# A change to a kernel

A Trainium2 kernel in raw Bass. Each change is traced through the code before it is run; then its result is given, and at the end why.

## The inputs

From the reference program:

~~~python
D_MODEL = 1024
BATCH = 1
SEQ = 512
DEPTH = 1
DEC_BATCH = 8
DEC_SEQ = 4
PAST_LEN = 2048
PAGE_SIZE = 128
N_META = 16
MLA_HEADS = 8
QK_NOPE = 64
QK_ROPE = 32
V_DIM = 64
Q_RANK = 256
KV_RANK = 128
ROPE_THETA = 10000.0
Q_BLOCK = 128
SM_SCALE = (QK_NOPE + QK_ROPE) ** -0.5
ML_HEADS = 4
ML_DH = 128
ML_W = ML_HEADS * ML_DH
CHUNK = 64
MLA_W = MLA_HEADS * V_DIM
MIX_W = MLA_W + ML_W
O_CQ = 0
O_CKV = O_CQ + Q_RANK
O_KR = O_CKV + KV_RANK
O_MQ = O_KR + QK_ROPE
O_MK = O_MQ + ML_W
O_MV = O_MK + ML_W
O_MO = O_MV + ML_W
O_G = O_MO + ML_W
IN_W = O_G + 2 * ML_HEADS
PEER_HEADS = 8
N_KEYS = 128
N_EXPERTS = N_KEYS * N_KEYS
PEER_DQ = 256
PEER_TOPK = 16
PEER_BLOCK = 256
DN_ALPHA = (2.0 * DEPTH) ** 0.25
DN_BETA = (8.0 * DEPTH) ** -0.25
EPS = 1e-5
kernel_name = "hymba_mla_mlstm_peer_step"
~~~

The reference program's inputs, by name, type and shape:

~~~text
x_prompt: float32 [1, 512, 1024]
x_sample: float32 [8, 4, 1024]
cache_ckv: float32 [1, 160, 128, 128]
cache_kpe: float32 [1, 160, 128, 32]
page_table: int32 [8, 16]
state_C: float32 [1, 8, 4, 128, 128]
state_n: float32 [1, 8, 4, 128]
state_m: float32 [1, 8, 4]
meta_tokens: float32 [16, 1024]
ln_in_g: float32 [1024]
ln_in_b: float32 [1024]
w_in: float32 [1, 1024, 2472]
b_gates: float32 [1, 8]
q_norm_g: float32 [1, 256]
w_qb: float32 [1, 256, 768]
kv_norm_g: float32 [1, 128]
w_kvb: float32 [1, 128, 1024]
mh_norm_g: float32 [1, 512]
w_o: float32 [1, 1024, 1024]
ln1_g: float32 [1, 1024]
ln1_b: float32 [1, 1024]
w_pq: float32 [1, 1024, 2048]
sub_keys: float32 [1, 8, 2, 128, 128]
expert_u: float32 [1, 16384, 1024]
expert_v: float32 [1, 16384, 1024]
ln2_g: float32 [1, 1024]
ln2_b: float32 [1, 1024]
~~~

## The kernel

This version passes the check below. Parts that the changes do not touch are left out, as marked.

~~~python
import collections
from contextlib import ExitStack
import concourse.bass as bass
from concourse import mybir
ALU = mybir.AluOpType
ACT = mybir.ActivationFunctionType
F32 = mybir.dt.float32
F32R = mybir.dt.float32r
I32 = mybir.dt.int32
U32 = mybir.dt.uint32
AX = mybir.AxisListType.X
D = 1024
KD = D // 128
NS = 32
SB, SS = 8, 4
NMETA = 16
NPR = 528
NT = NS + NPR
R = (112, 128, 64, 128, 128)
T = (0, 112, 240, 304, 432)
TI = len(R)
ST = 2
S0 = T[ST]
GROUPS = ((0, 1), (2, 3, 4))
G0 = (0, 240)
GW = (240, 320)
LAST = (95, 127, 63, 127, 127)
NF = 64
NV = 32
NH, NOPE, ROPE, VD = 8, 64, 32, 64
MH, DH = 4, 128
QR, KVR = 256, 128
SM_SCALE = float((NOPE + ROPE) ** -0.5)
PAGES, PAGE = 16, 128
PH, NK, TOPK = 8, 128, 16
ALPHA = float(2.0 ** 0.25)
BIG = 1e30
SLOTS = PH * TOPK
RECORD = KVR + PAGE
# ... lines 40 to 48 left out
ITER = LATE * 3 // 2
U_QUERY = 0
U_BACK = 3
# ... lines 52 to 59 left out
HS = 24
# ... lines 61 to 65 left out
CONSTS = dict(ident=128, iota=128, ones=128, mask=sum(MASKW), lt0=R[0], ltc=128, lt2=R[ST], sl63=128, sl127=128, sl95=128,
              smask=SB * NS, lsel=NS, selb=SB, lastb=SB, pmask=1, part=1, part32=1, cos=TI * 16, sin=TI * 16)
VECS = dict(qg=QR, kvg=KVR, mhg=MH * DH, bg=2 * MH, m0=MH)
def offsets(table, at=0):
# ... lines 70 to 77 left out
LNV = HID + TI * D
FB = LNV + 2 * D
HTA = FB + 7168
HTB = HTA + KD * GW[0]
# ... lines 82 to 89 left out
XB = ZK0 + 3 * 3 * 512
# ... lines 91 to 97 left out
def build(nc, x, consts, vecs, lnin, ln1, ln2, wts, w_qb, w_uk, w_uv, sub_keys,
          eu, ev, ur, vr, cache, kpet, pages, ct0, nt0,
          o_y, o_ckv, o_kpe, o_c, o_n, o_m, o_cs, o_ns):
    with ExitStack() as ctx:
        lo = ctx.enter_context(nc.sbuf_tensor("lo", [128, BODY], F32))
        ps = ctx.enter_context(nc.psum_tensor("ps", [128, 8, 512], F32))
# ... lines 104 to 111 left out
        def view(off, *dims, rows=128, r0=0):
            n = 1
            for d in dims:
                n *= d
            assert off + n <= BODY or off >= BODY, (off, n)
            a = lo[r0:r0 + rows, off:off + n] if off < BODY else hi[r0:r0 + rows, off - BODY:off - BODY + n]
            if len(dims) == 1:
                return a
            if len(dims) == 2:
                return a.rearrange("p (a b) -> p a b", a=dims[0])
            if len(dims) == 3:
                return a.rearrange("p (a b c) -> p a b c", a=dims[0], b=dims[1])
            return a.rearrange("p (a b c d) -> p a b c d", a=dims[0], b=dims[1], c=dims[2])
# ... lines 125 to 127 left out
        ident, iota, ones = const("ident"), const("iota"), const("ones")
        smask = const("smask", SB, NS, rows=NS)
# ... lines 130 to 134 left out
        def small(*dims, rows=128):
            n = 1
            for d in dims:
                n *= d
            v = view(small_at[0], *dims, rows=rows)
            small_at[0] += n
            assert small_at[0] <= HID
            return v
        st6 = small(MH, 6)
        mv2, mvh = small(2), small(MH, 2)
        rstd, rs1, rs4 = small(TI + 1), small(1), small(MH)
        gat = small(TI, 2 * MH)
        gabs, glog = small(TI, MH), small(TI, MH)
        lf, cum, cs = small(TI, MH), small(TI, MH), small(TI, MH)
        mmab = small(TI, 2, MH)
        mpv, mprev = small(TI + 1, MH), small(TI + 1, MH)
        mml = small(2 * MH)
        wsl, dec = small(TI, MH), small(TI, MH)
        emm, am, nm = small(TI, MH), small(TI, MH), small(TI, MH)
        den, dni, rden, mx4 = small(MH), small(MH), small(MH), small(MH)
        mx1, rsum, rrec = small(3, 1), small(3, 1), small(3, 1)
        ssq = small(TI, 2)
# ... lines 157 to 163 stand in the diff
        pick = small(3, SLOTS)
        dlate = small(LATE)
        pfirst = pidx.bitcast(I32).rearrange("p b k -> p (b k)")
        hid = view(HID, TI, D)
        xq = view(XQ, D)
        lnv = view(LNV, 2, D)
        hT = [view(HTA, KD, GW[0]), view(HTB, KD, GW[1])]
        olT = [view(HTA, NH, GW[0]), view(HTB, NH, GW[1])]
        tt = view(TT0, 2, NT)
        z0 = view(Z0, TI, Z0W)
        wuk, wuv = view(WQ, 4, 128), view(WQ + 512, NH * VD)
        WQB = WQ + 1024
# ... lines 176 to 184 left out
        class Attention:
            def __init__(self, at, g):
# ... lines 187 to 203 left out
                at = max(at, XB + 2 * KD * 512 + 464) if g else min(at, HTA - 2560)
# ... lines 205 to 207 left out
                self.vws = [view(at + 1536 + 512 * m, MH, DH, rows=NS) for m in range(2)]
                norms = FB + (RING - 1) * D if g else at
# ... lines 210 to 212 left out
                self.rq = view(at + 1024, 4, NH, 16)
                self.qrc = view(at + 1536, NH, 4, ROPE, rows=NS)
                self.end = at + 2560
        att = [Attention(FB, 0), Attention(XB, 1)]
        assert att[0].end <= HTA and att[1].end <= XQ
        ct = view(HID + ST * D, MH * SB, DH)
        qs = view(WQB, SB, NH * SS)
        qrz = view(WQB + 256, SB, 4, NH * SS)
        numi = view(HTA, MH, DH, rows=NS)
        CA = PAGES * RECORD
# ... lines 223 to 234 stand in the diff
        sv = [view(LNV + n * 512, 16, TOPK) for n in (0, 1, 0, 1, 2, 2)]
        siu = [view(LNV + n * 512 + 256, 16, TOPK).bitcast(U32) for n in (0, 1, 0, 1, 2, 2)]
        tks = view(TS0, 4, NK)
        tkc = view(TS0, 8, NCAND)
# ... lines 239 to 244 left out
        CODES = HTA + 4 * GW[1]
        assert CODES + 5 * SLOTS <= HTB
# ... lines 247 to 250 left out
        ring = [view(FB + n * D, D) for n in range(RING)]
        FT = FB + RING * D
# ... lines 253 to 296 left out
        halves, quarters = view(CO["mask"][0], D), [view(CO["mask"][0] + D, D), view(CO["mask"][0] + 2 * D, D), view(HTA, D)]
        yhigh = view(HTA, 2, 512)
        assert CO["mask"][0] + 3 * D <= V_END
        def as32(ap):
            return ap.bitcast(F32)
        s = {n: sem(n) for n in (
            "zeroed x0_in x1_in x_in ident_in consts_in ln_in ln1_in ln2_in w_in0 w_in1 uk_in qb_in ct_in sk_in "
            "dve_step act_step var_ready std_ready ln_done ht_ps ht_done z_ps z_done ssq_ready rms_std tok_done tt_ps tt_done "
            "q_ps q_done rot_done qrt_ps qrt_done qrc_ready qrs_ps qs_ready ls_abs ls_log lf_ready cum_ps cs_ready "
            "mla_s mla_max mla_exp mla_p mla_tps mla_pt mla_o mla_done "
# ... lines 307 to 313 stand in the diff
            "early_in0 early_in1 es_ps ea_done eo_out0 eo_out1 u_in0 u_in1 v_in0 v_in1 g_in0 g_in1 xh_done xl_done uh_done ul_done vh_done vl_done s_ps a_done hd_done hh_done hl_done "
            "y_ps yh_done acc_in out_tok out_state out_y").split()}
        w_in = [s["w_in0"], s["w_in1"]]
        c_in, d_in = [s[f"c_in{n}"] for n in range(2)], [s[f"d_in{n}"] for n in range(2)]
# ... lines 318 to 324 left out
        NJ = TI * NH
# ... lines 326 to 379 left out
        def bc(ap, axis, n):
            return ap.unsqueeze(axis).broadcast_to(list(ap.shape[:axis]) + [n] + list(ap.shape[axis:]))
        block = ctx.enter_context(nc.Block())
        @block.sync
        def _(sp):
# ... lines 385 to 397 left out
            def tokens_out(g):
                sp.wait_ge(s["tok_done"], g + 1)
                for i in GROUPS[g]:
                    sp.dma_start(o_ckv[tile(i), :], z0[0:R[i], i, QR:QR + KVR]).then_inc(s["out_tok"], 16)
                    sp.dma_start(o_kpe[tile(i), :], z0[0:R[i], i, QR + KVR:QR + KVR + ROPE]).then_inc(s["out_tok"], 16)
            sp.dma_start(hid[:, 0, :], x[0]).then_inc(s["x0_in"], 16)
            sp.dma_start(lnv, lnin).then_inc(s["ln_in"], 16)
            sp.dma_start(ident, consts[:, 0:128]).then_inc(s["ident_in"], 16)
# ... lines 406 to 412 left out
            sp.dma_start(pfirst, pages).then_inc(s["pb_in"], 16)
# ... lines 414 to 424 left out
            sp.dma_start(held.rearrange("i p d -> p i d"), hid[:, ST:TI, :]).then_inc(s["held_io"], 16)
# ... lines 426 to 443 left out
            def load_pages(b, rows):
                for k, row in enumerate(rows):
                    sp.dma_start(cach[b % 2][:, k, :], cache[bass.ds(row, PAGE), :]).then_inc(c_in[b % 2], 16)
            sp.wait_ge(s["idx_ready"], 1)
            sp.wait_ge(s["held_io"], 16)
            load_pages(0, page_rows(0))
            tokens_out(1)
            rows = page_rows(1)
            sp.wait_ge(s["qs_ready"], 1)
            load_pages(1, rows)
            for b in range(2, SB):
                rows = page_rows(b)
                sp.wait_ge(s["sm_o"], b - 1)
                sp.wait_ge(s["sm_s"], b)
                load_pages(b, rows)
            sp.wait_ge(s["sm_done"], SB)
# ... lines 460 to 464 left out
            sp.dma_start(hid[:, ST:TI, :], held.rearrange("i p d -> p i d")).then_inc(s["held_io"], 16)
# ... lines 466 to 501 left out
            for c in range(NCH):
# ... lines 503 to 505 left out
                if c == (T[TI - 1] - S0) // CH + 1:
                    sp.wait_ge(s["oh2_done"], (T[TI - 1] - S0) // 4 + 1)
# ... lines 508 to 568 left out
        def _(pe):
# ... lines 570 to 676 left out
            def mla_turn(j):
# ... lines 678 to 682 left out
                for t in range(i + 1):
                    last = nc.tensor.transpose(ps[0:R[t], tbank(j) + t // 4, (t % 4) * r:(t % 4 + 1) * r],
                                               att[grp(i)].s[j % 3][0:r, tile(t)], ident[0:r, 0:r])
                last.then_inc(s["mla_tps"], 1)
            def mla_values(j):
                i = j // NH
# ... lines 689 to 692 left out
                for t in range(i + 1):
                    last = nc.tensor.matmul(ps[:, vbank(j), vcols(j)], z0[0:R[t], t, QR:QR + KVR], att[grp(i)].pt[0:R[t], j % 2, t * r:(t + 1) * r],
                                            start=(t == 0), stop=(t == i))
                last.then_inc(s["mla_o"], 1)
            def attention(i0, i1, samples=False):
                j0, j1 = i0 * NH, i1 * NH
                for j in range(j0, j1 + 3):
                    b, odd = divmod(j - j0, 2)
                    if j < j1:
                        mla_scores(j, j0)
                    if not samples and j in BESIDE:
# ... lines 704 to 718 stand in the diff
                        sm_values(b)
                pe.wait_ge(s["mla_done"], j1)
            def sm_scores(b):
# ... lines 722 to 762 stand in the diff
                pe.wait_ge(s["dg_ready"], i + 1)
                nc.tensor.matmul(ps[0:r, at.dg, 0:MH * r], ones[0:r, 0:r], att[g].dg[0:r, 0:MH * r], start=True, stop=True)\
                    .then_inc(s["dg_ps"], 1)
                for h in range(MH):
# ... lines 767 to 769 left out
                if i >= 1:
                    pe.wait_ge(s["cst_done"], i)
                    for h in range(MH):
                        nc.tensor.matmul(ps[0:r, at.inter, h * 128:(h + 1) * 128], mqT[g][:, h, local(i)], cst[:, h * 128:(h + 1) * 128],
                                         start=True, stop=True)
                        last = nc.tensor.matmul(ps[0:r, at.small, h:h + 1], mqT[g][:, h, local(i)], cst[:, 512 + h:513 + h],
# ... lines 776 to 780 left out
                nc.tensor.matmul(ps[:, at.small, 8:16], const(f"sl{LAST[i]}")[0:r, :], mmab[0:r, i].rearrange("p a h -> p (a h)"),
# ... lines 782 to 881 left out
            def keys(b):
# ... lines 883 to 887 left out
                if g == 0:
# ... lines 889 to 891 left out
                    nc.tensor.matmul(ps[o:o + NV, bank, 2 * NK:3 * NK], pqT[:, b % 2, NF:NF + NV], skT[:, hp, :], start=True, stop=True,
                                     tile_position=(0, o))
# ... lines 894 to 962 left out
            def down(p, n_h, first, final):
                pe.wait_ge(s["hl_done"], n_h)
                pe.wait_ge(s["vl_done"], n_h)
                for i in GROUPS[1]:
# ... lines 967 to 972 left out
                    for n, (m, a, b) in enumerate(products):
                        for half in range(2):
                            last = nc.tensor.matmul(ps[m, 2 * slot(i) + half, :], a, b[p][:, half * 512:(half + 1) * 512],
                                                    start=(first and n == 0), stop=(final and n == len(products) - 1),
                                                    skip_group_check=True)
# ... lines 978 to 1026 left out
            pe.wait_ge(s["sm_done"], SB)
# ... lines 1028 to 1052 left out
            for half in range(2):
                last = nc.tensor.matmul(ps[0:r, half, :], ident[r:2 * r, r:2 * r], yhigh[r:2 * r, half, :], start=False, stop=True,
                                        skip_group_check=True)
            last.then_inc(s["y_ps"], 1)
        @block.scalar
        def _(act):
            steps = [0]
            def step(ins):
                steps[0] += 1
                ins.then_inc(s["act_step"], 1)
                act.wait_ge(s["act_step"], steps[0])
            def copy(out, in_):
                return nc.scalar.activation(out, in_, ACT.Copy)
# ... lines 1066 to 1098 left out
            def token_copies(g):
                for i in GROUPS[g]:
# ... lines 1101 to 1105 left out
                    copy(mkT[g][:, :, local(i)], ps[:, a + 1, 0:4 * r].rearrange("p (k t) -> p k t", k=4)).then_inc(s["tt_done"], 1)
# ... lines 1107 to 1124 left out
            def forget_logs(g):
                a, b = GROUPS[g][0], GROUPS[g][-1] + 1
                act.wait_ge(s["ls_abs"], g + 1)
                step(nc.scalar.activation(glog[:, a:b], gabs[:, a:b], ACT.Exp, scale=-1.0))
                nc.scalar.activation(glog[:, a:b], glog[:, a:b], ACT.Ln, bias=1.0).then_inc(s["ls_log"], 1)
            def mla_exp(j):
                i = j // NH
                r = R[i]
                act.wait_ge(s["mla_max"], j + 1)
                p = att[grp(i)].s[j % 3][0:r, 0:MASKW[i]]
                nc.scalar.activation(p, p, ACT.Exp, bias=mx1[0:r, j % 3], scale=-1.0, accum_out=rsum[0:r, j % 3])\
                    .then_inc(s["mla_exp"], 1)
            def mla_pt(j):
                i = j // NH
# ... lines 1139 to 1141 left out
                n = min(i + 1, 4) * R[i]
                pt = att[grp(i)].pt
                last = copy(pt[:, j % 2, 0:n], ps[:, tbank(j), 0:n])
                if i == 4:
# ... lines 1146 to 1167 stand in the diff
                for h in range(MH):
                    p = att[g].w[0:r, h * r:(h + 1) * r]
                    nc.scalar.activation(p, p, ACT.Exp, bias=nm[0:r, i, h:h + 1]).then_inc(s["ml_w"], 1)
                nc.scalar.activation(emm[0:r, i, :], mmab[0:r, i, 1, :], ACT.Exp, scale=-1.0)
                nc.scalar.activation(am[0:r, i, :], am[0:r, i, :], ACT.Exp).then_inc(s["ml_w"], 1)
# ... lines 1173 to 1175 left out
                nc.scalar.activation(wsl[0:r, i, :], wsl[0:r, i, :], ACT.Exp)
                nc.scalar.activation(dec[:, i, :], dec[:, i, :], ACT.Exp).then_inc(s["ws_exp"], 1)
# ... lines 1178 to 1180 left out
                copy(att[g].pm[0:r, 0:MH * r], ps[0:r, ml_bank.wt, 0:MH * r]).then_inc(s["ml_pt"], 1)
# ... lines 1182 to 1186 left out
            def mixed(g):
                for m in range(4):
                    act.wait_ge(s["xm_ps"], MB[g] + m + 1)
                    copy(xm[g][:, m, :], ps[:, m, 0:GW[g]]).then_inc(s["xm_done"], 1)
# ... lines 1191 to 1200 left out
            def query_copy(b):
# ... lines 1202 to 1205 left out
                copy(pqT[:, b % 2, 0:GW[g]], ps[:, b % 4, 0:GW[g]]).then_inc(s["pq_done"], 1)
            def score_copy(b):
# ... lines 1208 to 1210 left out
                if g == 0:
# ... lines 1212 to 1215 left out
                    copy(sc[1][:, hp, :], ps[:, bank, NK:2 * NK]).then_inc(s["sc_done"], 1)
                else:
                    copy(scB[:, :, hp, :], ps[:, bank, 0:3 * NK].rearrange("p (i k) -> p i k", k=NK)).then_inc(s["sc_done"], 1)
# ... lines 1219 to 1226 left out
            def softmax_exp(i, nh):
                n = turn(i)
                act.wait_ge(s["tk_lin"], n + 1)
                nc.scalar.activation(ex[:, n % 2, 0:nh], cv2[n % 2][:, 0:nh], ACT.Exp).then_inc(s["tk_exp"], 1)
# ... lines 1231 to 1246 left out
            def gate_products():
# ... lines 1248 to 1251 left out
                for i in GROUPS[1]:
                    r = R[i]
                    act.wait_ge(s["tr_ps"], slot(i) + 1)
                    if i > ST:
                        act.wait_ge(s["oh1_done"], (T[i] - S0) // 4)
                        act.wait_ge(s["oh2_done"], (T[i] - S0) // 4)
                    copy(ohT[:, :, 0:r], ps[:, 6, 0:3 * r].rearrange("p (n t) -> p n t", n=3)).then_inc(s["tr_done"], 1)
# ... lines 1259 to 1270 left out
            def round_u(p, n_in, n_free):
# ... lines 1272 to 1274 left out
                copy(uh[p[1]], uraw[p[0]][:, p[1], :]).then_inc(s["uh_done"], 1)
            def round_v(p, n_in, n_free):
# ... lines 1277 to 1279 left out
                copy(vh[p[1]], vraw[p[0]][:, p[1], :]).then_inc(s["vh_done"], 1)
# ... lines 1281 to 1285 left out
            def round_hidden(p, n_hd, n_free):
# ... lines 1287 to 1289 left out
                copy(hh[p], ab[:, p, :]).then_inc(s["hh_done"], 1)
# ... lines 1291 to 1346 left out
            nc.scalar.activation(wss, wss, ACT.Exp).then_inc(s["sws_exp"], 1)
# ... lines 1348 to 1356 left out
            for b in range(HS):
# ... lines 1358 to 1365 left out
                if b == 1:
                    act.wait_ge(s["es_ps"], HS)
                    copy(xh, hT[1]).then_inc(s["xh_done"], 1)
# ... lines 1369 to 1376 left out
            copy(yhigh[r:2 * r], ps[r:2 * r, 0:2, :]).then_inc(s["yh_done"], 1)
# ... lines 1378 to 1380 left out
        def _(pool):
# ... lines 1382 to 1404 left out
            pool.wait_ge(s["idx_ready"], 1)
            pool.wait_ge(s["tk_pick"], 3)
            pool.wait_ge(s["held_io"], 16)
# ... lines 1408 to 1412 left out
            for b in range(SB):
                u_fetches(at, at + U_SAMPLE - U_BACK)
                if b + 2 < SB:
                    pool.wait_ge(s["sm_o"], b + 1)
                    pool.wait_ge(s["sm_s"], b + 2)
# ... lines 1418 to 1443 left out
        def _(dve):
            steps = [0]
            v = nc.vector
            def step(ins):
                steps[0] += 1
                ins.then_inc(s["dve_step"], 1)
                dve.wait_ge(s["dve_step"], steps[0])
# ... lines 1451 to 1461 left out
            def page_rows():
                dve.wait_ge(s["pb_in"], 16)
# ... lines 1464 to 1473 left out
                v.tensor_copy(pidx, pf).then_inc(s["idx_ready"], 1)
            def token_norms(g):
# ... lines 1476 to 1484 left out
                v.tensor_scalar(ssq[:, a:b, 1], ssq[:, a:b, 1], 1.0 / QR, 1e-6, ALU.mult, ALU.add).then_inc(s["ssq_ready"], 1)
# ... lines 1486 to 1497 left out
                for i in GROUPS[g]:
                    ckv, cq = z0[:, i, QR:QR + KVR], z0[:, i, 0:QR]
# ... lines 1500 to 1502 left out
            def rotate_queries(g):
                dve.wait_ge(s["q_done"], QB[g] + 4 + len(GROUPS[g]))
                for i in GROUPS[g]:
                    r = R[i]
                    qv = att[g].qrk[0:r, slot(i), :].rearrange("p (h r) -> p h r", h=NH)
                    a, b, rq = qv[:, :, 0:16], qv[:, :, 16:32], att[g].rq[0:r]
                    ci, si = bc(cos[0:r, i, :], 1, NH), bc(sin[0:r, i, :], 1, NH)
# ... lines 1510 to 1513 left out
                    v.tensor_tensor(a, rq[:, 0], rq[:, 1], ALU.subtract)
                    v.tensor_tensor(b, rq[:, 2], rq[:, 3], ALU.add).then_inc(s["rot_done"], 1)
                    dve.wait_ge(s["rot_done"], i + 1)
            def sample_queries():
                q0 = att[1].qrk[0:NS, 0, :].rearrange("p (h r) -> p h r", h=NH)
                for c in range(4):
# ... lines 1520 to 1533 stand in the diff
                step(v.tensor_tensor(gat[:, a:b], z0[:, a:b, QR + KVR + ROPE:Z0W], bc(const("bg"), 1, b - a), ALU.add))
                f = gat[:, a:b, MH:2 * MH]
                v.scalar_tensor_tensor(gabs[:, a:b], f, -1.0, f, ALU.mult, ALU.max).then_inc(s["ls_abs"], 1)
                step(v.tensor_scalar(lf[:, a:b], f, 0.0, None, ALU.min))
                dve.wait_ge(s["ls_log"], g + 1)
                v.tensor_tensor(lf[:, a:b], lf[:, a:b], glog[:, a:b], ALU.subtract).then_inc(s["lf_ready"], 1)
# ... lines 1540 to 1543 left out
                v.tensor_tensor(cs[:, a:b], gat[:, a:b, 0:MH], cum[:, a:b], ALU.subtract).then_inc(s["cs_ready"], 1)
                dve.wait_ge(s["cs_ready"], g + 1)
            def dot(n):
                i = int(n >= FSETS[0])
                k = n - i * FSETS[0]
                rows = hid[:, 1, :] if i else hid[:, 0, :] if n < NF else xq
                dve.wait_ge(r_in[n % RING], 16 * (n // RING + 1))
                v.tensor_tensor_reduce(ring[n % RING], ring[n % RING], rows, 1.0, 0.0, ALU.mult, ALU.add, adot[:, i, k:k + 1])\
                    .then_inc(s["f_done"], 1)
            def dots(n0, n1):
                for n in range(n0, n1):
                    dot(n)
                    if n + 1 == NF:
                        dve.wait_ge(s["f_done"], n + 1)
                        v.tensor_scalar(hid[0:NF, 0, :], hid[0:NF, 0, :], ALPHA, None, ALU.mult)
                        v.memset(hid[NF:128, 0, :], 0.0)
                    if n + 1 == NF + NV:
                        dve.wait_ge(s["f_done"], n + 1)
                        v.tensor_scalar(xq[0:NV, :], xq[0:NV, :], ALPHA, None, ALU.mult)
                        v.memset(xq[NV:2 * NV, :], 0.0)
                        v.memset(xq[2 * NV:128, :], 0.0).then_inc(s["dots_done"], 1)
# ... lines 1565 to 1568 left out
            def mla_max(j):
# ... lines 1570 to 1575 left out
                v.tensor_tensor_reduce(att[grp(i)].s[j % 3][0:r, 0:nk], src, mask(i), 1.0, 3e38, ALU.add, ALU.min, mx1[0:r, j % 3])\
                    .then_inc(s["mla_max"], 1)
            def mla_norm(j):
                i = j // NH
                r = R[i]
                dve.wait_ge(s["mla_exp"], j + 1)
                step(v.reciprocal(rrec[0:r, j % 3], rsum[0:r, j % 3]))
                p = att[grp(i)].s[j % 3][0:r, 0:MASKW[i]]
                v.tensor_scalar(p, p, rrec[0:r, j % 3], None, ALU.mult).then_inc(s["mla_p"], 1)
            def mla_copy(j):
                i, h = divmod(j, NH)
                dve.wait_ge(s["mla_o"], j + 1)
                c = NS if i == ST else 0
                v.tensor_copy(olT[grp(i)][:, h, local(i)][:, c:R[i]], ps[:, vbank(j), vcols(j)][:, c:R[i]])\
                    .then_inc(s["mla_done"], 1)
            def attention(i0, i1, samples=False, at=0, each=0):
                j0, j1 = i0 * NH, i1 * NH
                for j in range(j0, j1 + 4):
                    b, odd = divmod(j - j0, 2)
                    if j >= j0 + 4:
# ... lines 1596 to 1622 stand in the diff
                a = att[g]
                w4 = a.w[0:r, 0:MH * r].rearrange("p (h t) -> p h t", h=MH)
                if i >= 1:
                    dve.wait_ge(s["dg_ps"], i)
                v.tensor_tensor(a.dg[0:r, 0:MH * r].rearrange("p (h t) -> p h t", h=MH), bc(ident[0:r, 0:r], 1, MH),
                                bc(cs[0:r, i, :], 2, r), ALU.mult).then_inc(s["dg_ready"], 1)
                dots(at, at + each)
# ... lines 1630 to 1632 left out
                for h in range(MH):
                    ins = v.tensor_tensor_reduce(w4[:, h], ps[0:r, bank.dg, h * r:(h + 1) * r], mask(i, T[i]), 1.0, -3e38,
                                                 ALU.subtract, ALU.max, mx4[0:r, h:h + 1])
# ... lines 1636 to 1639 left out
                v.tensor_tensor(am[0:r, i, :], mprev[0:r, i, :], mmab[0:r, i, 0], ALU.subtract).then_inc(s["ml_m"], 1)
                dots(at + each, at + 2 * each)
# ... lines 1642 to 1654 left out
                v.tensor_tensor(dec[:, i, :], mpv[:, i, :], mml[:, 0:MH], ALU.subtract).then_inc(s["ws_lin"], 1)
# ... lines 1656 to 1690 left out
                v.tensor_tensor(hb, num, bc(rden[0:r], 2, DH), ALU.mult).then_inc(s["ml_h"], 1)
# ... lines 1692 to 1732 left out
            def new_states():
                dve.wait_ge(s["nst_ps"], 1)
                step(v.tensor_copy(mlast, ps[0:NS, 3, 8:8 + MH]))
                v.tensor_tensor(wss, cs[0:NS, ST, :], mlast, ALU.subtract).then_inc(s["sst_lin"], 1)
                v.tensor_tensor(sR, bc(am[0:NS, ST, :], 2, SB), bc(const("lastb", rows=NS), 1, MH), ALU.mult).then_inc(s["sst_lin"], 1)
                dve.wait_ge(s["sws_exp"], 1)
                v.tensor_tensor(wsb, bc(wss, 2, SB), bc(const("selb", rows=NS), 1, MH), ALU.mult).then_inc(s["sst_lin"], 1)
# ... lines 1740 to 1746 left out
                def state_values(b):
                    if b >= 2:
                        dve.wait_ge(s["sst_ps"], b)
                    v.tensor_tensor(att[1].vws[b % 2], zv[0:NS, 0, :].rearrange("p (h v) -> p h v", h=MH), bc(wsb[:, :, b], 2, DH),
                                    ALU.mult).then_inc(s["vwb_ready"], 1)
                state_values(0)
                for b in range(SB):
                    if b + 1 < SB:
                        state_values(b + 1)
                    dve.wait_ge(s["sst_ps"], b + 2)
                    for h in range(MH):
                        c = h * SB + b
# ... lines 1759 to 1795 stand in the diff
                    half, i = m // nt, GROUPS[g][m % nt]
                    r = R[i]
                    if m and each:
                        dots(at, at + each[m - 1])
                        at += each[m - 1]
# ... lines 1801 to 1831 left out
            def best_sums(i, rest):
# ... lines 1833 to 1845 left out
                v.tensor_tensor(cv[:, 0:nh], cv[:, 0:nh], bc(tsum[:, 0:nh], 2, TOPK), ALU.subtract).then_inc(s["tk_lin"], 1)
# ... lines 1847 to 1911 left out
            def onehots(i, g0, g1):
                for g in range(g0, min(g1, R[i] // 4)):
# ... lines 1914 to 1918 left out
                    v.tensor_tensor(oh2[q % 3].rearrange("p t (a b) -> p t a b", a=8), bc(high[:, 4 * g:4 * g + 4], 3, 16),
                                    bc(low[:, 4 * g:4 * g + 4], 2, 8), ALU.mult).then_inc(s["oh2_done"], 1)
                    v.tensor_tensor(oh1[q % 3], bc(iota, 1, 4), bc(ohT[:, 0, 4 * g:4 * g + 4], 2, NK), ALU.is_equal)\
                        .then_inc(s["oh1_done"], 1)
            def low_u(p, n):
                dve.wait_ge(s["uh_done"], n)
                v.tensor_tensor(ul[p[1]], uraw[p[0]][:, p[1], :], as32(uh[p[1]]), ALU.subtract).then_inc(s["ul_done"], 1)
            def low_v(p, n):
                dve.wait_ge(s["vh_done"], n)
                v.tensor_tensor(vl[p[1]], vraw[p[0]][:, p[1], :], as32(vh[p[1]]), ALU.subtract).then_inc(s["vl_done"], 1)
# ... lines 1929 to 1933 left out
            def low_hidden(p, n):
                dve.wait_ge(s["hh_done"], n)
                v.tensor_tensor(hx[p][:, 0:LOW], ab[:, p, 0:LOW], as32(hh[p][:, 0:LOW]), ALU.subtract)
                v.tensor_tensor(hl[p], ab[:, p, LOW:GW[1]], as32(hh[p][:, LOW:GW[1]]), ALU.subtract).then_inc(s["hl_done"], 1)
# ... lines 1938 to 2058 left out
            dve.wait_ge(s["held_io"], 32)
# ... lines 2060 to 2083 left out
            for b in range(HS):
# ... lines 2085 to 2094 left out
                if b == 2:
# ... lines 2096 to 2098 left out
                    v.tensor_tensor(xl, hT[1], as32(xh), ALU.subtract).then_inc(s["xl_done"], 1)
# ... lines 2100 to 2107 left out
            last, each = (NK - HS) // 8 - 1, ITER // 8
# ... lines 2109 to 2121 left out
def shape_constants():
# ... lines 2123 to 2126 left out
    at = R[0]
# ... lines 2128 to 2131 left out
    assert at == NPR
    k = np.arange(NS)
    seq = np.full((TI, 128), -1)
    seq[ST, 0:NS] = k // SS
    past = PAGES * PAGE
    pos[ST, 0:NS] = past + k % SS
# ... lines 2138 to 2141 left out
    c["ident"][:] = np.eye(128)
    c["iota"][:] = np.arange(128)
    c["ones"][:] = 1
    for i in range(TI):
        a, r = T[i], R[i]
        c["mask"][:r, MASKO[i]:MASKO[i] + MASKW[i]] = np.where(may[a:a + r, 0:a + r], 0, BIG)
        for name, at in (("lt0", 0), ("ltc", 1), ("lt2", ST)):
            if i == at:
                c[name][:r] = may[a:a + r, a:a + r].T
# ... lines 2151 to 2157 stand in the diff
    c["lastb"][:NS] = k[:, None] == np.arange(SB)[None] * SS + SS - 1
    c["pmask"][NS:] = 1
    c["part"][:, 0] = np.arange(128)
    c["part32"][:, 0] = np.arange(128) % ROPE
    inv = np.float32(10000.0) ** (-np.arange(16, dtype=np.float32) / np.float32(16))
    ang = (pos.astype(np.float32)[:, :, None] * inv.astype(np.float32)).astype(np.float32)
    for name, f in (("cos", np.cos), ("sin", np.sin)):
        c[name][:] = np.where(pos[:, :, None] >= 0, f(ang), 0).astype(np.float32).transpose(1, 0, 2).reshape(128, -1)
    where = np.zeros(NPR, np.int64)
    prompt = (fs < 0)
    where[fp[prompt]] = np.arange(NT)[prompt]
    return np.concatenate([c[k] for k in CONSTS], axis=1), where
def kernel(**inputs):
# ... lines 2171 to 2174 left out
    def rows(*vs):
        return np.ascontiguousarray(np.stack([np.broadcast_to(v.reshape(-1), (128, v.size)) for v in vs], 1))
    def tiles(w):
        return w.reshape(-1, 128, w.shape[1]).transpose(1, 0, 2)
    consts, where = shape_constants()
# ... lines 2180 to 2206 left out
    ins = dict(
        x=x, consts=consts, vecs=vecs, lnin=rows(a["ln_in_g"], a["ln_in_b"]),
        ln1=rows(a["ln1_g"], a["ln1_b"]), ln2=rows(a["ln2_g"], a["ln2_b"]), wts=wts, w_qb=w_qb, w_uk=w_uk, w_uv=w_uv,
        sub_keys=sub_keys, eu=eu, ev=ev, ur=a["expert_u"][0], vr=a["expert_v"][0],
        cache=np.concatenate([ckv_c, ckv_c.transpose(0, 2, 1)], axis=2).reshape(-1, 2 * 128),
        kpet=kpe_c.transpose(0, 2, 1).reshape(-1, PAGE),
# ... lines 2213 to 2226 left out
    own = np.arange(S0, S0 + NS)
# ... lines 2228 to 2235 left out
~~~

## The check

Each version is built for the chip and then run in the instruction-level simulator with its race detector on. The run must end, and the outputs must be finite and agree with the reference within bounds. A version can fail by a data race, a semaphore race, a deadlock, NaN or inf, wrong values, a read of memory that it has not written, or a refusal by the build. The simulator fills memory that was never written with NaN and refuses most reads of bytes that still belong to an earlier tile.

## Change 1, to the kernel above

~~~diff
--- before.py
+++ after.py
@@ -157,7 +157,7 @@
         pidx, kidx = small(SB, PAGES).bitcast(U32), small(SB, 4).bitcast(U32)
         cst = small(MH * DH + MH)
         nq, nqs = small(MH, SB, rows=NS), small(MH, rows=NS)
-        wss, mlast, mrow = small(MH, rows=NS), small(MH, rows=NS), small(1, rows=NS)
+        wss, mlast = small(MH, rows=NS), small(MH, rows=NS)
         sR, wsb, aLb = small(MH, SB, rows=NS), small(MH, SB, rows=NS), small(MH * SB)
         nst, numT = small(MH, SB), small(MH, NS)
         tsum = small(PH)
@@ -223,12 +223,15 @@
         EB, XA = HID + ST * D, att[1].free
         assert XA + CA <= XQ and EB + CA + 2 * 544 <= LNV + 2 * D + 64
         cach = [view(at, PAGES, RECORD) for at in (EB, XA)]
-        pT = [view(at, PAGES + 1, NS) for at in (EB + CA, HTA + 1024)]
         kT = [view(HTA + n * 512, 4, PAGE) for n in range(2)]
         SM = EB + CA + 544
-        smx, smm = view(HTA + 1568, NS), view(HTA + 1600, NS)
-        smd, sme = view(SM, NS, rows=NS), view(SM + NS, NS)
-        smo = view(SM + 2 * NS, 128, rows=NS)
+        pS, pT = view(EB + CA, 4, PAGE), view(HTA + 1024, 4, 128)
+        ownS, ownT = view(EB + CA + 512, NS, rows=NS), view(HTA + 1536, NS, rows=NS)
+        sgap, sfac, spart, sdiv = (view(SM + n * 128, 4, NS, rows=1) for n in range(4))
+        swide, sval = view(HTA + 1568, 128), view(HTA + 1696, 4, NS)
+        smin, ssum, omin, osum = (view(HTA + 1824 + n, 1) for n in range(4))
+        lmin, lsum = (view(HTA + 1828 + n * NS, NS, rows=1) for n in range(2))
+        assert HTA + 1828 + 2 * NS <= HTB
         sc = [view(WQB, 8, NK), view(MQ0 - 16 * NK, 16, NK)] + [view(ZONE + n * 16 * NK, 16, NK) for n in range(3)] + [view(FB + 4 * D, 4, NK)]
         assert MQ0 - 16 * NK >= WQB + 8 * NK
         scB = view(ZONE, 3, 16, NK)
@@ -307,7 +310,7 @@
             "dg_ready dg_ps ml_m ml_w ml_qk ml_int ml_sel ws_lin ws_exp vw_ready cst_ps cst_done ml_p ml_tps ml_pt ml_num ml_h "
             "hvar hstd ml_gated inter_ps inter_done "
             "nst_ps sst_lin sws_exp vwb_ready sst_ps sst_done "
-            "held_io pb_in idx_ready c_in0 c_in1 d_in0 d_in1 sm_s sm_max sm_mt sm_dg sm_mb sm_sub sm_exp sm_sum sm_o sm_div sm_t sm_done "
+            "held_io pb_in idx_ready c_in0 c_in1 d_in0 d_in1 sm_s sm_min sm_exp sm_tps sm_pt sm_o sm_gap sm_fac sm_div sm_wide sm_done "
             "xm_ps xm_done wo_ps res_done pq_ps pq_done sc_ps sc_done tk_lin tk_exp tk_pick dup_in "
             "r_in0 r_in1 r_in2 r_in3 r_in4 r_in5 f_done dots_done gg_done "
             "tr_ps tr_done oh1_done oh2_done gm_ps ev_done gs_in0 gs_in1 "
@@ -704,15 +707,13 @@
                         projection(1, *BESIDE[j])
                     if samples and b < SB:
                         if odd:
-                            sm_spread(b)
+                            sm_turn(b)
                         else:
                             sm_scores(b)
+                    if samples and 1 <= b <= SB and not odd:
+                        sm_spread(b - 1)
                     if j0 + 2 <= j < j1 + 2:
                         mla_turn(j - 2)
-                    if samples and b < SB and not odd:
-                        sm_turn(b)
-                    if samples and 1 <= b <= SB and not odd:
-                        sm_back(b - 1)
                     if j >= j0 + 3:
                         mla_values(j - 3)
                     if samples and b < SB and odd:
@@ -722,41 +723,42 @@
                 pe.wait_ge(c_in[b % 2], 16 * SP_PAGES * (b // 2 + 1))
                 pe.wait_ge(d_in[b % 2], 16 * (PAGES - SP_PAGES + 4) * (b // 2 + 1))
                 if b >= 1:
-                    pe.wait_ge(s["sm_sub"], b)
-                for n in range(4):
-                    nc.tensor.matmul(ps[:, 4, n * 4 * NS:(n + 1) * 4 * NS], kT[b % 2][:, n, :],
-                                     qrz[:, b].rearrange("p a q -> p (a q)"), start=(n == 0), stop=False,
-                                     skip_group_check=True)
-                for k in range(PAGES):
-                    nc.tensor.matmul(ps[:, 4, k * NS:(k + 1) * NS], cach[b % 2][:, k, KVR:KVR + PAGE], qs[:, b, :],
-                                     start=False, stop=True, skip_group_check=True)
+                    pe.wait_ge(s["sm_exp"], b)
+                nc.tensor.matmul(ps[:, 4, :], qrz[:, b].rearrange("p a q -> p (a q)"), kT[b % 2].rearrange("p n k -> p (n k)"),
+                                 start=True, stop=False, skip_group_check=True)
+                for a in range(4):
+                    o = a * NS
+                    nc.tensor.matmul(ps[o:o + NS, 4, :], qs[:, b, :], cach[b % 2][:, a:PAGES:4, KVR:KVR + PAGE],
+                                     start=False, stop=True, tile_position=(0, o), skip_group_check=True)
                 own = ps[0:NS, 5, 0:NS]
-                nc.tensor.matmul(own, tt[:, 0, S0:S0 + NS], qs[:, b, :], start=True, stop=False)
-                nc.tensor.matmul(own, tt[0:32, 1, S0:S0 + NS], qrz[0:32, b, 0, :],
+                nc.tensor.matmul(own, qs[:, b, :], tt[:, 0, S0:S0 + NS], start=True, stop=False)
+                nc.tensor.matmul(own, qrz[0:32, b, 0, :], tt[0:32, 1, S0:S0 + NS],
                                  start=False, stop=True, tile_position=(0, 0)).then_inc(s["sm_s"], 1)
             def sm_turn(b):
-                pe.wait_ge(s["sm_max"], b + 1)
-                nc.tensor.transpose(ps[0:NS, 5, 128:256], smx, ident).then_inc(s["sm_mt"], 1)
-            def sm_spread(b):
-                pe.wait_ge(s["sm_dg"], b + 1)
-                nc.tensor.matmul(ps[:, 5, 256:256 + NS], ones[0:NS, :], smd, start=True, stop=True).then_inc(s["sm_mb"], 1)
-            def sm_values(b):
                 pe.wait_ge(s["sm_exp"], b + 1)
                 if b >= 1:
+                    pe.wait_ge(s["sm_pt"], b)
+                for n in range(4):
+                    nc.tensor.transpose(ps[:, 6, n * 128:(n + 1) * 128], pS[:, n, :], ident)
+                nc.tensor.transpose(ps[0:NS, 5, 32:64], ownS, ident[0:NS, 0:NS])
+                nc.tensor.transpose(ps[0:1, 5, 64:192], smin, ident)
+                nc.tensor.matmul(ps[0:1, 5, 192:320], ssum, ident, start=True, stop=False, skip_group_check=True)
+                nc.tensor.matmul(ps[0:1, 5, 192:192 + NS], osum[0:NS], ident[0:NS, 0:NS], start=False, stop=True,
+                                 skip_group_check=True).then_inc(s["sm_tps"], 1)
+            def sm_values(b):
+                pe.wait_ge(s["sm_pt"], b + 1)
+                if b >= 1:
                     pe.wait_ge(s["sm_done"], b)
-                p = pT[b % 2]
                 for k in range(PAGES):
-                    nc.tensor.matmul(ps[0:NS, 6, 0:KVR], p[:, k, :], cach[b % 2][:, k, 0:KVR], start=(k == 0), stop=False,
-                                     skip_group_check=True)
-                nc.tensor.matmul(ps[0:NS, 6, 0:KVR], p[0:NS, PAGES, :], z0[0:NS, ST, QR:QR + KVR], start=False, stop=True,
-                                 skip_group_check=True)
-                pe.wait_ge(s["sm_sum"], b + 1)
-                nc.tensor.matmul(ps[0:NS, 6, KVR:KVR + 1], sme, ones[:, 0:1], start=True, stop=False, skip_group_check=True)
-                nc.tensor.matmul(ps[0:NS, 6, KVR:KVR + 1], p[0:NS, PAGES, :], ones[0:NS, 0:1], start=False, stop=True,
+                    n, a = divmod(k, 4)
+                    nc.tensor.matmul(ps[:, 7, a * NS:(a + 1) * NS], cach[b % 2][:, k, 0:KVR], pT[:, n, a * NS:(a + 1) * NS],
+                                     start=(k == 0), stop=False, skip_group_check=True)
+                nc.tensor.matmul(ps[:, 7, 0:NS], z0[0:NS, ST, QR:QR + KVR], ownT, start=False, stop=True,
                                  skip_group_check=True).then_inc(s["sm_o"], 1)
-            def sm_back(b):
+            def sm_spread(b):
                 pe.wait_ge(s["sm_div"], b + 1)
-                nc.tensor.transpose(ps[:, 7, 0:NS], smo, ident[0:NS, 0:NS]).then_inc(s["sm_t"], 1)
+                nc.tensor.matmul(ps[:, 5, 320:448], ones[0:1, :], sdiv.rearrange("p a q -> p (a q)"), start=True, stop=True)\
+                    .then_inc(s["sm_wide"], 1)
             def ml_tile(i, jobs=()):
                 g, r, n = grp(i), R[i], slot(i)
                 at = ml_bank
@@ -1146,22 +1148,33 @@
                     last = copy(pt[:, j % 2, n:n + R[i]], ps[:, tbank(j) + 1, 0:R[i]])
                 last.then_inc(s["mla_pt"], 1)
             def sm_exp(b):
-                act.wait_ge(s["sm_sub"], b + 1)
-                p = pT[b % 2]
-                nc.scalar.activation(p[:, 0:PAGES, :], p[:, 0:PAGES, :], ACT.Exp)
-                nc.scalar.activation(p[0:NS, PAGES, :], p[0:NS, PAGES, :], ACT.Exp).then_inc(s["sm_exp"], 1)
+                act.wait_ge(s["sm_min"], b + 1)
+                nc.scalar.activation(pS.rearrange("p n k -> p (n k)"), ps[:, 4, :], ACT.Exp, bias=smin, scale=-1.0, accum_out=ssum)
+                nc.scalar.activation(ownS, ownS, ACT.Exp, bias=smin[0:NS], scale=-1.0, accum_out=osum[0:NS]).then_inc(s["sm_exp"], 1)
+            def sm_pt(b):
+                act.wait_ge(s["sm_tps"], b + 1)
+                copy(pT.rearrange("p n k -> p (n k)"), ps[:, 6, :])
+                copy(ownT, ps[0:NS, 5, 32:64]).then_inc(s["sm_pt"], 1)
+            def sm_factor(b):
+                act.wait_ge(s["sm_gap"], b + 1)
+                nc.scalar.activation(sfac, sgap, ACT.Exp, scale=-1.0).then_inc(s["sm_fac"], 1)
             def attention(i0, i1, samples=False):
                 j0, j1 = i0 * NH, i1 * NH
                 for j in range(j0, j1 + 2):
                     b, odd = divmod(j - j0, 2)
                     if j < j1:
                         mla_exp(j)
+                    if samples and b < SB and odd:
+                        sm_pt(b)
                     if j >= j0 + 2:
                         mla_pt(j - 2)
                     if not samples and j in BESIDE:
                         projected(1, *BESIDE[j])
-                    if samples and b < SB and odd:
-                        sm_exp(b)
+                    if samples and b < SB:
+                        if odd:
+                            sm_factor(b)
+                        else:
+                            sm_exp(b)
             def ml_tile(i, jobs=()):
                 g, r = grp(i), R[i]
                 act.wait_ge(s["ml_m"], i + 1)
@@ -1520,14 +1533,13 @@
                     ins = v.tensor_copy(att[1].qrc[:, :, c, :], q0)
                 ins.then_inc(s["qrc_ready"], 1)
                 dve.wait_ge(s["q_done"], QB[1] + NQ[1])
-                v.tensor_scalar(qs.rearrange("p b (h t) -> p b h t", h=NH),
-                                att[1].ql[:, :, 0:NS].rearrange("p h (b t) -> p b h t", b=SB), -1.0, None, ALU.mult)
+                v.tensor_copy(qs.rearrange("p b (h t) -> p b h t", h=NH), att[1].ql[:, :, 0:NS].rearrange("p h (b t) -> p b h t", b=SB))
                 dve.wait_ge(s["qrs_ps"], 1)
                 step(v.memset(qrz, 0.0))
                 for n in range(4):
                     o = 32 * n
-                    ins = v.tensor_scalar(qrz[o:o + 32, :, n, :].rearrange("p b (h t) -> p b h t", h=NH),
-                                          ps[o:o + 32, 6, 0:256].rearrange("p (h b t) -> p b h t", h=NH, b=SB), -1.0, None, ALU.mult)
+                    ins = v.tensor_copy(qrz[o:o + 32, :, n, :].rearrange("p b (h t) -> p b h t", h=NH),
+                                        ps[o:o + 32, 6, 0:256].rearrange("p (h b t) -> p b h t", h=NH, b=SB))
                 ins.then_inc(s["qs_ready"], 1)
             def forget_gates(g):
                 a, b = GROUPS[g][0], GROUPS[g][-1] + 1
@@ -1596,27 +1608,21 @@
                         mla_copy(j - 4)
                     if j < j1:
                         mla_max(j)
-                    if samples and 1 <= b <= SB:
-                        if odd:
-                            sm_out(b - 1)
-                        else:
-                            sm_divide(b - 1)
-                    if samples and b < SB:
-                        if odd:
-                            sm_shift(b)
-                        else:
-                            sm_max(b)
+                    if samples and b < SB and odd:
+                        sm_gaps(b)
                     if j0 + 1 <= j <= j1:
                         mla_norm(j - 1)
-                    if samples and b < SB:
-                        if odd:
-                            sm_sums(b)
-                        else:
-                            sm_diag(b)
+                    if samples and 1 <= b <= SB and not odd:
+                        sm_divide(b - 1)
                     if samples and j < j1:
                         n = each - U_BACK if odd else U_BACK
                         dots(at, at + n)
                         at += n
+                    if samples and not odd:
+                        if b < SB:
+                            sm_least(b)
+                        if 1 <= b <= SB:
+                            sm_out(b - 1)
             def ml_tile(i, at=0, each=0, jobs=()):
                 g, r, n = grp(i), R[i], slot(i)
                 bank = ml_bank
@@ -1759,37 +1765,28 @@
                         ins = v.scalar_tensor_tensor(ct[:, c, :], ct[:, c, :], aLb[:, c:c + 1],
                                                      ps[:, b % 2, h * 128:(h + 1) * 128], ALU.mult, ALU.add)
                     ins.then_inc(s["sst_done"], 1)
-            def sm_max(b):
+            def sm_least(b):
                 dve.wait_ge(s["sm_s"], b + 1)
-                if b >= 2:
-                    dve.wait_ge(s["sm_o"], b - 1)
-                v.tensor_reduce(smx, ps[:, 4, :].rearrange("p (g q) -> p q g", q=NS), AX, ALU.max)
-                own = pT[b % 2][0:NS, PAGES, :]
-                step(v.tensor_tensor(own, ps[0:NS, 5, 0:NS], smask[:, b, :], ALU.add))
-                v.tensor_tensor(smx[0:NS], smx[0:NS], own, ALU.max).then_inc(s["sm_max"], 1)
-            def sm_diag(b):
-                dve.wait_ge(s["sm_mt"], b + 1)
-                step(v.tensor_reduce(mrow, ps[0:NS, 5, 128:256], AX, ALU.max))
-                v.tensor_scalar(smd, ident[0:NS, 0:NS], mrow, None, ALU.mult).then_inc(s["sm_dg"], 1)
-            def sm_shift(b):
-                dve.wait_ge(s["sm_mb"], b + 1)
-                p, m = pT[b % 2], smm
-                step(v.tensor_copy(m, ps[:, 5, 256:256 + NS]))
-                v.tensor_tensor(p[0:NS, PAGES, :], p[0:NS, PAGES, :], m[0:NS], ALU.subtract)
-                v.tensor_tensor(p[:, 0:PAGES, :], ps[:, 4, :].rearrange("p (g q) -> p g q", q=NS), bc(m, 1, PAGES),
-                                ALU.subtract).then_inc(s["sm_sub"], 1)
-            def sm_sums(b):
-                dve.wait_ge(s["sm_exp"], b + 1)
-                if b >= 1:
-                    dve.wait_ge(s["sm_o"], b)
-                v.tensor_reduce(sme, pT[b % 2][:, 0:PAGES, :].rearrange("p g q -> p q g"), AX, ALU.add).then_inc(s["sm_sum"], 1)
+                v.tensor_tensor_reduce(ownS, ps[0:NS, 5, 0:NS], smask[:, b, :], 1.0, 3e38, ALU.add, ALU.min, omin[0:NS])
+                step(v.tensor_reduce(smin, ps[:, 4, :], AX, ALU.min))
+                v.tensor_tensor(smin[0:NS], smin[0:NS], omin[0:NS], ALU.min).then_inc(s["sm_min"], 1)
+            def sm_gaps(b):
+                dve.wait_ge(s["sm_tps"], b + 1)
+                least = ps[0:1, 5, 64:192].rearrange("p (a q) -> p a q", a=4)
+                step(v.tensor_reduce(lmin, least.rearrange("p a q -> p q a"), AX, ALU.min))
+                v.tensor_tensor(sgap, least, bc(lmin, 1, 4), ALU.subtract).then_inc(s["sm_gap"], 1)
             def sm_divide(b):
-                dve.wait_ge(s["sm_o"], b + 1)
-                step(v.reciprocal(mrow, ps[0:NS, 6, KVR:KVR + 1]))
-                v.tensor_scalar(smo, ps[0:NS, 6, 0:KVR], mrow, None, ALU.mult).then_inc(s["sm_div"], 1)
+                dve.wait_ge(s["sm_fac"], b + 1)
+                step(v.tensor_tensor(spart, ps[0:1, 5, 192:320].rearrange("p (a q) -> p a q", a=4), sfac, ALU.mult))
+                step(v.tensor_reduce(lsum, spart.rearrange("p a q -> p q a"), AX, ALU.add))
+                step(v.reciprocal(lsum, lsum))
+                v.tensor_tensor(sdiv, sfac, bc(lsum, 1, 4), ALU.mult).then_inc(s["sm_div"], 1)
             def sm_out(b):
-                dve.wait_ge(s["sm_t"], b + 1)
-                v.tensor_copy(olT[1][:, :, 4 * b:4 * b + 4], ps[:, 7, 0:NS].rearrange("p (h t) -> p h t", h=NH)).then_inc(s["sm_done"], 1)
+                dve.wait_ge(s["sm_wide"], b + 1)
+                step(v.tensor_copy(swide, ps[:, 5, 320:448]))
+                step(v.tensor_tensor(sval.rearrange("p a q -> p (a q)"), ps[:, 7, 0:128], swide, ALU.mult))
+                v.tensor_reduce(olT[1][:, :, 4 * b:4 * b + 4], sval.rearrange("p a (h t) -> p h t a", h=NH), AX, ALU.add)\
+                    .then_inc(s["sm_done"], 1)
             def output(g, at=0, each=()):
                 nt = len(GROUPS[g])
                 for m in range(2 * nt):
@@ -2151,7 +2148,7 @@
     for n in set(LAST):
         c[f"sl{n}"][n] = 1
     r = np.arange(NH * SS) % SS
-    c["smask"][:NS] = np.stack([np.where((k[:, None] // SS == b) & (k[:, None] % SS <= r[None]), 0, -BIG)
+    c["smask"][:NS] = np.stack([np.where((k[None] // SS == b) & (k[None] % SS <= r[:, None]), 0, BIG)
                                 for b in range(SB)], 1).reshape(NS, -1)
     c["lsel"][:NS] = (k[:, None] == (k[None] // SS) * SS + SS - 1)
     c["selb"][:NS] = k[:, None] // SS == np.arange(SB)[None]
~~~

### Trace

1. The hunks in order.
 - `mrow` is dropped from the small area.
 - The views are replaced: `pS`, `ownS`, `sgap/sfac/spart/sdiv` go into the EB/SM area, and `pT`, `ownT`, `swide`, `sval`, `smin…osum`, `lmin/lsum` go at HTA+1024 and above.
 - The sm semaphores are renamed.
 - The PE attention order and `sm_scores/turn/values/spread` change, on banks 4, 5, 6 and 7.
 - ACT gains `sm_pt` and `sm_factor`.
 - `qs` and `qrz` lose their factor of -1.
 - The DVE order and its `sm_*` bodies change.
 - `smask` is transposed and its sign flips.

2. Space. `pS` takes EB+CA..+512 and `ownS` takes ..+544. The four views at SM end at EB+CA+1056, and the kept assert allows EB+CA+1088. At HTA, `kT` ends at 1024, `pT` at 1536, `ownT` at 1568, `swide` at 1696, `sval` at 1824, the four columns at 1828, and `lmin/lsum` at 1892. HTB is HTA+8·240 = HTA+1920, so the new assert holds. Columns 1632 to 1892 are newly used here. They lie inside `olT[0]` and inside the span from `CODES` = HTA+1280. The lines that fill `CODES` are left out. `olT[0]` belongs to group 0, and the old `smx` already stood inside its span.

3. Is the sign right? `mla_exp` computes `scale=-1.0` with a minimum as bias, so the projected queries already yield negated scores. The old `qs` multiplied by -1 and took a maximum. The new `qs` is a plain copy and `sm_least` takes a minimum, with `Exp` at bias `smin` and scale -1. The mask is now +BIG with rows q and columns k. Its shape is (32, SB, 32), and `own` has `qs` stationary, so its rows are q. These agree.

4. Page order. Old output column n·128+a·32+q held page 4n+a. The new rope matmul gives row a·32+q and column n·128+pos. The nope matmul writes rows o=32a from `a:PAGES:4`. For a=3 those are pages 3, 7, 11 and 15, again 4n+a. `start=True` covers all four quadrants of bank 4 first, so the later `start=False` writes add. Column position 32a matches the output's start partition. The moving operand is [128,4,128] into a 512-column output. The element counts agree, and the Trainium skill does not say that shapes must match further.

5. Values. Transposing `pS[:, n, :]` gives key by (a q). Page k uses n,a = divmod(k,4), matching step 4. At k=0 `start=True` clears bank 7's bits on all partitions. k=1, 2, 3 land on clear bits in other columns and overwrite, and k=4 onwards adds. The PSUM page states this behaviour. The own values add into columns 0..31, which are group a=0. `smin[0:NS]` includes `omin`, so own and pages share the shift there.

6. Sums. `ssum`ᵀ·ident writes [0:1, 192:320] with start. `osum` then adds into 192:224, where the bits were just set. `lmin` is the minimum over a, `sgap` is at least 0, the factor is exp(-gap), and `sdiv` is factor over total. `ones[0:1]` spreads it to 128 partitions. `sm_out` multiplies and reduces over a into h·4+t columns, matching the `qs` layout. A +BIG entry exponentiates to 0, and no divisor is zero.

7. Operand rules. Every DVE two-input operation has at most one PSUM input: `swide` is copied out before the product with bank 7. All SBUF operands of the `sm_*` bodies start at partition 0. Each of the PE's multi-row operands is in SBUF. `accum_out`, `tensor_tensor_reduce` with ADD/MIN and fp32 transposes all appear in other printed lines.

8. Byte hazards, first trip b=0 into b=1.
 - Bank 4: `sm_scores(1)` waits `sm_exp>=1`. ACT had waited `sm_min`, which follows the DVE reduce. Closed.
 - `pS`, `ssum`, `smin`: DVE and ACT rewrite them after `sm_s>=2`. PE posted that after `sm_turn(0)`, and PE matmuls complete in order. Closed.
 - Bank 6: `sm_turn(1)` waits `sm_pt>=1`.
 - `pT`: `sm_pt(1)` waits `sm_tps>=2`, which is behind `sm_values(0)` on PE.
 - Bank 5 64:320: DVE runs `sm_gaps(0)` and `sm_divide(0)` before `sm_least(1)`, whose `sm_min` leads through `sm_exp` to `sm_turn(1)`.
 - Bank 5 320:448: `sm_spread(1)` waits `sm_div>=2`, behind `sm_out(0)` on DVE.
 - Bank 7: `sm_values(1)` waits `sm_done>=1`. `sm_out(0)` waits only `sm_wide`, but `sm_spread(0)` follows `sm_values(0)` on PE, so in-order completion covers it.
 - `sfac`, `sgap`, `sdiv` each alternate through `sm_gap`, `sm_fac` and `sm_wide`.

9. Same-engine reads after writes on DVE. `lmin`, `spart`, `lsum`, `swide` and `sval` are each produced under `step`. `omin` precedes a stepped reduce on a FIFO engine, so it has finished. ACT's two exponentials share no output.

10. Deadlock, even turn j=2b.
 - PE posts `sm_s`, then waits `sm_div>=b`. DVE reaches `sm_divide(b-1)` after `mla_max(j)` and `mla_norm(j-1)`, neither of which needs anything PE issues after that wait.
 - It needs `sm_fac`, from ACT's previous odd turn, fed by `sm_gaps` on DVE and `sm_turn` on PE, both in that turn. DVE then posts `sm_min`, and `sm_out` waits for the spread already reached.
 - On the odd turn `sm_turn(b)` waits ACT's `sm_exp(b)`, behind `mla_pt(j-2)` of the even turn, whose transposes PE issued there. `sm_values(b)` waits `sm_pt`, before any later PE work.
 - Last: j=j0+16 has b=8, even. It spreads, divides and outputs sample 7, and `sm_done` reaches 8. No cycle appears.

11. DMA reloads. `load_pages(2)` waits `sm_o>=1` and `sm_s>=2`, and both readers of slot 0 are done then. The pool's waits for `kT` are the same. The reload of `hid` waits `sm_done>=SB`, after every reader of `cach[0]`.

12. Is one PSUM bank touched by two engines at once? The own write of `sm_scores(b)` at bank 5 0:32 waits only `sm_exp>=b`, while `sm_divide(b-1)` may read 192:320. `sm_pt` on ACT and `sm_gaps` on DVE both start at `sm_tps`. `sm_turn(b)` may also meet the `swide` copy. The bytes are disjoint but the bank and quadrant are the same, and the PSUM page says the silicon reports a collision. This stays open if the detector counts banks.

13. How far that matters: the sample turns hold banks 4 to 7, leaving 0 to 3 for prompt attention. A last-tile score row of 560 columns needs two banks, `tbank` plus one is two banks as well, and `vbank` with `vcols` shares one by columns. The ordering there is left out, so this only suggests that sharing by columns is tolerated.

14. Weighing. Values, masks, space, waits and byte order all close. The riskiest new access is DVE's bank 7 read in `sm_out`, closed by `sm_wide` from `sm_spread`, which PE issues after `sm_values`. The residual danger is step 12's bank 5 overlap, a possible race rather than a byte conflict. The forecast is a pass.

Verdict before the run: it passes the check (chance of passing: 72 in 100).

### Result

The version failed with a data race.

~~~text
PsumBankConflict: PSUM bank conflict (core 0): Activation READ(ps) and the earlier DVE READ(ps) both use PSUM bank 5, partitions 0-31, and nothing orders them: the earlier instruction is DVE instruction #693 and engine Activation is only synchronized with DVE instructions through #692.
Prior Instruction I-10631 : DVE TensorReduce wait:S[sm_tps]>=1 out=[dt.float32@lo_set+22092:[[24744, 1], [1, 32]]] in=[dt.float32@ps_set+2624:[[4096, 1], [1, 32], [32, 4]]] op=AluOpType.min axis=AxisListType.X  update:S[dve_step]++1
Current Instruction I-6467 : ACT Activation out=[dt.float32@lo_set+21800:[[24744, 32], [1, 32]]] in=[dt.float32@ps_set+2592:[[4096, 32], [1, 32]], 0, 1, 0] func=ActivationFunctionType.Copy  update:S[sm_pt]++1
~~~

## Trying a fix

Step 12 found it: DVE #693, the `lmin` reduce of `sm_gaps(0)`, and ACT's `ownT` copy both read bank 5, partitions 0-31. The repair orders every cross-engine pair on that bank, including `sm_spread(b-1)` against `sm_least(b)`, which step 12 omits.

~~~diff
--- before.py
+++ after.py
@@ -725,4 +725,5 @@
                 if b >= 1:
                     pe.wait_ge(s["sm_exp"], b)
+                    pe.wait_ge(s["sm_div"], b)
                 nc.tensor.matmul(ps[:, 4, :], qrz[:, b].rearrange("p a q -> p (a q)"), kT[b % 2].rearrange("p n k -> p (n k)"),
                                  start=True, stop=False, skip_group_check=True)
@@ -739,4 +740,5 @@
                 if b >= 1:
                     pe.wait_ge(s["sm_pt"], b)
+                    pe.wait_ge(s["sm_done"], b)
                 for n in range(4):
                     nc.tensor.transpose(ps[:, 6, n * 128:(n + 1) * 128], pS[:, n, :], ident)
@@ -1768,4 +1770,6 @@
             def sm_least(b):
                 dve.wait_ge(s["sm_s"], b + 1)
+                if b >= 1:
+                    dve.wait_ge(s["sm_wide"], b)
                 v.tensor_tensor_reduce(ownS, ps[0:NS, 5, 0:NS], smask[:, b, :], 1.0, 3e38, ALU.add, ALU.min, omin[0:NS])
                 step(v.tensor_reduce(smin, ps[:, 4, :], AX, ALU.min))
@@ -1773,4 +1777,5 @@
             def sm_gaps(b):
                 dve.wait_ge(s["sm_tps"], b + 1)
+                dve.wait_ge(s["sm_pt"], b + 1)
                 least = ps[0:1, 5, 64:192].rearrange("p (a q) -> p a q", a=4)
                 step(v.tensor_reduce(lmin, least.rearrange("p a q -> p q a"), AX, ALU.min))
~~~

`sm_gaps` now follows ACT's copy. `sm_scores(b)` follows `sm_divide(b-1)`, `sm_least(b)` follows `sm_spread(b-1)`, and `sm_turn(b)` follows `sm_out(b-1)`, so bank 5 passes from engine to engine. Each wait's producer stands earlier in the printed turn order, and `sm_divide` precedes the dots, so no cycle shows. The remaining risk is a second fault in banks 0 to 4, 6 or 7, whose left-out waits may have relied on the old order. Chance of passing: 77 in 100.

The patched version failed with a data race.

~~~text
RaceCondition: Single-core race (core 0)
WRITE(lo) without proper synchronization with prior op READ(lo) which is PE instruction #787, but this WRITE is only synchronized with PE instructions through #786. The current op is SDMA packets on SWDGE queue 0 (qPoolDynamic) engines 0,1,2,3,4,5,6,7,8,9,10,11,12,13,14,15 (#36 on engine 0).
Prior Instruction I-2854 :  PE Matmult wait:S[sm_div]>=1 out=[dt.float32@ps_set+2880:[[4096, 128], [1, 128]]] in=[dt.float32@lo_set+13000:[[24744, 1], [1, 128]], dt.float32@lo_set+256:[[24744, 1], [1, 128]]] start_tensor_calc=True stop_tensor_calc=True tile_size=(32, 128) tile_position=(0, 0)  update:S[sm_wide]++1
[cut]
~~~

### A second try, on top of the first

The bank 5 fault is gone; another one that it hid now shows. PE #787, `sm_spread(0)`, reads `sdiv` at `lo` 13000; the DMA write is ordered only through #786. `HTA + 1828` is 22092, so `HTA` is 20264 and `FB`, 7168 lower, is 13096. `sdiv` covers 13000 to 13127: its last 32 columns lie in `ring[0]`. The write range is cut, but page slots end at 12072 and `kT` starts at 20264, so the writer is likely a ring fetch. Change 1 set four 128-column views at `SM`; step 2 trusted an assert that allows 64 columns past `FB`. The repair must keep them below `FB`. `spart` can take `sgap`'s bytes, since `sm_divide` waits `sm_fac` before writing it; HTA has only 28 columns free.

~~~diff
--- before.py
+++ after.py
@@ -222,5 +222,5 @@
         CA = PAGES * RECORD
         EB, XA = HID + ST * D, att[1].free
-        assert XA + CA <= XQ and EB + CA + 2 * 544 <= LNV + 2 * D + 64
+        assert XA + CA <= XQ and EB + CA + 544 + 3 * 128 <= FB
         cach = [view(at, PAGES, RECORD) for at in (EB, XA)]
         kT = [view(HTA + n * 512, 4, PAGE) for n in range(2)]
@@ -228,5 +228,6 @@
         pS, pT = view(EB + CA, 4, PAGE), view(HTA + 1024, 4, 128)
         ownS, ownT = view(EB + CA + 512, NS, rows=NS), view(HTA + 1536, NS, rows=NS)
-        sgap, sfac, spart, sdiv = (view(SM + n * 128, 4, NS, rows=1) for n in range(4))
+        sgap, sfac, sdiv = (view(SM + n * 128, 4, NS, rows=1) for n in range(3))
+        spart = sgap
         swide, sval = view(HTA + 1568, 128), view(HTA + 1696, 4, NS)
         smin, ssum, omin, osum = (view(HTA + 1824 + n, 1) for n in range(4))
~~~

`sdiv` now ends at 13000, 96 columns below `ring[0]`, and the tightened assert states that bound. The new sharing is ordered: ACT has read `sgap` before `sm_fac`, and DVE reduces `spart` under `step` before the next `sm_gaps` writes `sgap`. The bank 5 waits stay as they are. What remains is a third fault further on, such as the newly used columns above `HTA + 1632`, whose other users are left out. That risk is moderate. Chance of passing: 80 in 100.

The patched version passed the check.

The pass bears out the layout fix together with the four bank 5 waits, of which none was tested singly; the patched version was not run on a chip. That the second writer was a ring fetch remains an inference, since its range is cut from the message and the lines that issue the fetches are left out. The patch cures both faults. Given up is, among others, the overlap of all of `sm_scores(b)` with `sm_divide(b-1)`. Only the `own` write needs that order, so the `sm_div` wait could stand just before `own`. In the same way the bank 6 transposes of `sm_turn(b)` now wait for `sm_out(b-1)`, though only the bank 5 writes need it. "page slots end at 12072" holds for `cach[0]` alone: `cach[1]` starts at `XA`.

## Why change 1 failed

The deciding rule is from the Trainium skill's PSUM page, and the first message agrees: two engines may not use one bank and 32-partition quadrant at once, "reads against reads included". Before the change DVE was the only reader of bank 5 in the sample code, and `sm_sub` held back the next `own` write.

The second fault falls under a plainer rule: columns that a ring buffer also owns may be written by a fetch as soon as the ring's own waits allow it, and those waits know nothing of a PE read of another view.

A chip can be harmed: the page reports error 1004 and wrong data for colliding reads. Whether these two coincide in time there was not run.

The trace in hindsight. Step 12 had the failing pair and the collision rule, then left it "open if the detector counts banks". The check lists a data race among the failures, and the result files the bank conflict under that heading. Step 13 excused it by assuming that banks shared by columns show tolerance; sharing is legal where semaphores order it.

By the printed waits, step 12's other two overlaps were unordered as well, though no run reported either: `sm_scores(b)` against `sm_divide(b-1)`, and `sm_turn(b)` against the `swide` copy. The patched version orders both.

Step 2 counted the columns rightly but measured them against the kept assert, not against the start of `ring[0]`. The first fault hid this one until the second run, and step 14's claim that space, waits and byte order close was wrong on all three.

To carry over. When a change adds or moves an engine's access to a PSUM bank, list every access by bank and quadrant and demand an ordering between different engines' accesses to the same bank and quadrant, even for read against read on disjoint columns. Compare each regrown SBUF view with the start of its live neighbour, not only with an old assert.
